# A change to a kernel

A Trainium2 kernel in raw Bass for eight cores. Each change is traced through the code before it is run; then its result is given, and at the end why.

## The inputs

From the reference program:

~~~python
D_MODEL = 1024
BATCH = 8
SEQ = 2048
DEPTH = 1
DEC_BATCH = 128
DEC_SEQ = 8
PAST_LEN = 16384
PAGE_SIZE = 128
MIX_DIM = D_MODEL
CONV_DIM = MIX_DIM // 2
CONV_HEADS = 8
CONV_W = 3
POOL_DIM = MIX_DIM - CONV_DIM
POOL_WINDOWS = (2, 4, 8, 16)
POOL_GROUPS = len(POOL_WINDOWS)
POOL_GDIM = POOL_DIM // POOL_GROUPS
POOL_HIST = max(POOL_WINDOWS) - 1
IN_DIM = 3 * CONV_DIM + POOL_DIM
D_FF = 2816
EPS = 1e-6
kernel_name = "hybrid_conv_pool_macaron_decode_step"
def setup_inputs(seed: int = 0) -> dict:
    key = jax.random.key(seed)
    ks = jax.random.split(key, 24)
    f = jnp.float32
    nrm = lambda k, shape, s: jax.random.normal(k, shape, f) * s
    return {
        "x_prompt": nrm(ks[0], (BATCH, SEQ, D_MODEL), 1.0),
        "x_sample": nrm(ks[1], (DEC_BATCH, DEC_SEQ, D_MODEL), 1.0),
        "state_conv": nrm(ks[2], (DEC_BATCH, CONV_W - 1, CONV_DIM), 0.5),
        "state_pool": nrm(ks[3], (DEC_BATCH, POOL_HIST, POOL_DIM), 1.0),
        "norm_ffn1": 1.0 + nrm(ks[4], (D_MODEL,), 0.05),
        "ffn1_gate": nrm(ks[5], (D_MODEL, D_FF), D_MODEL ** -0.5),
        "ffn1_up": nrm(ks[6], (D_MODEL, D_FF), D_MODEL ** -0.5),
        "ffn1_down": nrm(ks[7], (D_FF, D_MODEL), D_FF ** -0.5),
        "norm_mix": 1.0 + nrm(ks[8], (D_MODEL,), 0.05),
        "w_in": nrm(ks[9], (D_MODEL, IN_DIM), D_MODEL ** -0.5),
        "conv_w": nrm(ks[10], (CONV_W, CONV_DIM), CONV_W ** -0.5),
        "pool_w": nrm(ks[11], (POOL_GROUPS, POOL_GDIM, POOL_GDIM), POOL_GDIM ** -0.5),
        "pool_scale": 1.0 + nrm(ks[12], (POOL_DIM,), 0.05),
        "w_out": nrm(ks[13], (MIX_DIM, D_MODEL), MIX_DIM ** -0.5),
        "norm_ffn2": 1.0 + nrm(ks[14], (D_MODEL,), 0.05),
        "ffn2_gate": nrm(ks[15], (D_MODEL, D_FF), D_MODEL ** -0.5),
        "ffn2_up": nrm(ks[16], (D_MODEL, D_FF), D_MODEL ** -0.5),
        "ffn2_down": nrm(ks[17], (D_FF, D_MODEL), D_FF ** -0.5),
        "norm_final": 1.0 + nrm(ks[18], (D_MODEL,), 0.05),
    }
~~~

## The kernel

This version passes the check below. Parts that the changes do not touch are left out, as marked.

~~~python
import numpy as np
from collections import namedtuple
from contextlib import ExitStack
import concourse.bass as bass
import concourse.mybir as mybir
from concourse.bass_utils import run_bass_kernel_spmd
F32 = mybir.dt.float32
BF16 = mybir.dt.bfloat16
ALU = mybir.AluOpType
AF = mybir.ActivationFunctionType
NCORES = 8
D = 1024
DFF = 2816
KC = 8
TP = 2048
TS = 128
NTOK = TP + TS
NT = 17
SSEQ = 16
ST = 8
CONVD = 512
POOLD = 512
EPS = 1e-6
WINDOWS = (2, 4, 8, 16)
NPAIR = 11
STANDARD = frozenset((0, 11, 22, 33, 43))
BLOCKS = [[0], [1, 2], [3, 4], [5, 6], [7, 8], [9, 10]]
NHP = 2
MIX_ORDER = [0, 1, 2, 3, 4, 5, 6, 8, 7]
GU = namedtuple("GU", "n P jj tok0 N")
PR = namedtuple("PR", "n P mat m")
VV = namedtuple("VV", "P mat")
VC = namedtuple("VC", "P mat x")
MU = namedtuple("MU", "P x")
WC = namedtuple("WC", "P mat k")
TC = namedtuple("TC", "h k")
SG = namedtuple("SG", "n P")
DN = namedtuple("DN", "m blk tt dh")
DL = namedtuple("DL", "m blk i c0 N")
SQ = namedtuple("SQ", "n tt")
HP = namedtuple("HP", "n tt gi")
TR = namedtuple("TR", "n tt p")
FN = namedtuple("FN", "n tt")
FS = namedtuple("FS", "n tt")
WARM = namedtuple("WARM", "k")
PM = namedtuple("PM", "n g pr")
CV = namedtuple("CV", "n g i")
CA = namedtuple("CA", "n g i")
TB = namedtuple("TB", "n g i")
HL = namedtuple("HL", "n g i")
PX = namedtuple("PX", "n g pr")
HI = namedtuple("HI", "n g gi")
MP = namedtuple("MP", "n g pr")
CB = namedtuple("CB", "n g i")
PW = namedtuple("PW", "n g pr")
DT = namedtuple("DT", "n g gi")
WO = namedtuple("WO", "n g ti dh")
LW = namedtuple("LW", "P pch")
LM = namedtuple("LM", "what")
LD = namedtuple("LD", "what")
GB = namedtuple("GB", "k i")
def mix_tiles(g):
    return [16] if g == 8 else [2 * g, 2 * g + 1]
def spread(core, fill, lo, hi):
    out = []
    done = 0
    for i, c in enumerate(core):
        out.append(c)
        want = 0 if i < lo else len(fill) if i >= hi - 1 else (i - lo + 1) * len(fill) // (hi - lo)
        while done < want:
            out.append(fill[done])
            done += 1
    return out + fill[done:]
def pass_tiles(h):
    return list(range(8)) if h % 2 == 0 else list(range(8, 17))
class Plan:
    def __init__(self):
# ... lines 78 to 80 left out
        self.tr = 0
        self.mul_of = {}
        self.mul_at = {}
        self.prod_of = {}
# ... lines 85 to 90 left out
        self.pw_of = {}
        self.tail = []
        self.pending = []
        self.start()
        for h in (0, 1):
            self.half(h)
        self.n_prod1 = self.count.get(PR, 0)
        self.last_down(1)
        self.add((LD, "zero"))
        self.mixer()
        for h in (2, 3):
            self.half(h)
    def num(self, kind):
        self.count[kind] = self.count.get(kind, 0) + 1
        return self.count[kind] - 1
    def add(self, *us):
        for u in us:
            self.put(u)
    def put(self, u):
        kind = u[0]
        if kind in (VV, VC, MU, WC, TC, WARM, LW, LM, LD, GB):
            self.units.append(kind(*u[1:]))
            return
        if kind is PR:
            P, mat, m = u[1:]
            if m == 3:
                self.seq_of[P, mat] = len(self.seq_of)
            self.units.append(PR(self.num(PR), P, mat, m))
            self.prod_of[P, mat, m] = self.count[PR]
        elif kind is GU:
            self.units.append(GU(self.num(GU), *u[1:]))
            self.mul_of[u[1]] = self.count[GU]
            for tt in range(u[3] // 128, (u[3] + u[4]) // 128):
                self.mul_at[u[1], tt] = self.count[GU]
        elif kind is SG:
            self.sg_of[u[1]] = self.num(SG)
            self.units.append(SG(self.sg_of[u[1]], u[1]))
        elif kind in (DN, DL):
            self.units.append(kind(self.num(DN), *u[1:]))
            for P in u[1]:
                self.down_of[P] = self.count[DN]
        elif kind in (SQ, FS):
            self.norm_of[u[1]] = self.num(SQ)
            self.units.append(kind(self.norm_of[u[1]], u[1]))
        elif kind in (HP, FN):
# ... lines 136 to 143 left out
    def start(self):
        def gu(q, jj):
            return (GU, 0, jj, 256 * q, 256)
        def norm(tt):
            return (SQ, tt), (HP, tt, 0)
        self.add((GB, 0, 0), (WARM, 8), *norm(0), *norm(1))
        self.add((TR, 0, True), (TR, 1, True), (WARM, 2), *norm(2))
        self.add(gu(0, 0), (SQ, 3), (HP, 3, 0), (TR, 2, True))
        self.add(gu(0, 1), (TR, 3, True), *norm(4), (LW, 1, "g"))
        self.add(gu(1, 0), *norm(5), (TR, 4, True), (LW, 1, "u"))
        self.add(gu(1, 1), (TR, 5, True), *norm(6), (LW, 0, "d"))
        self.add(gu(2, 0), (TR, 6, True), *norm(7))
        self.add(gu(2, 1), (TR, 7, True), (LW, 2, "g"))
        self.add(gu(3, 0), gu(3, 1))
    def downs(self, h, pairs):
        blk = tuple(11 * h + p for p in pairs)
        return [(DN, blk, tt, dh) for tt in pass_tiles(h) for dh in range(2)]
    def strassen(self, P):
        core = [(PR, P, 0, 3), (PR, P, 0, 4), *self.tail, (PR, P, 0, 1), (PR, P, 0, 5), (VV, P, 0), (PR, P, 0, 2),
                (PR, P, 1, 3), (PR, P, 1, 4), (PR, P, 0, 6), (PR, P, 0, 7), (VC, P, 0, 22), (VC, P, 0, 11),
                (PR, P, 1, 1), (PR, P, 1, 5), (VV, P, 1), (MU, P, 12), (PR, P, 1, 2), (MU, P, 21)]
        self.tail = [(PR, P, 1, 6), (PR, P, 1, 7), (VC, P, 1, 22), (VC, P, 1, 11)]
        return core
    def standard(self, P, tok):
        core = [(GU, P, jj, tok + 512 * k, 512) for k in range(2) for jj in range(2)]
        core[1:1] = self.tail
        self.tail = []
        return core
    def half(self, h):
        B = NPAIR * h
        tok = 128 * pass_tiles(h)[0]
        h_strassen = any(B + q not in STANDARD for q in range(NPAIR))
        for p in range(NPAIR):
            P = B + p
            if P in STANDARD:
                core = self.standard(P, tok) if P else []
            else:
                core = self.strassen(P)
            if h % 2:
                core.append((SG, P))
            downs = self.pending
            if p % 2:
                n = len(downs) // 2 if p == 1 else len(downs) * 5 // 8
                downs, self.pending = downs[:n], downs[n:]
            else:
                self.pending = []
            if P == 43:
                self.finish(downs + core)
                return
            if p == 0:
                n = len([u for u in core if u[0] is not SG])
                core = spread(core[:n], downs[:11], n - 4, n) + core[n:] + downs[11:]
            elif p > 1 and p % 2 == 0:
                if P in STANDARD:
                    core = downs + core
                else:
                    core = spread(core, downs, 0, core.index((PR, P, 1, 5)))
            else:
                lo = core.index((PR, P, 1, 3)) if p > 1 and P not in STANDARD else 0
                core = spread(core, downs, lo, len(core) - 1)
            sums = []
            if p == 0 and h_strassen:
                i = max([k for k, u in enumerate(core) if u[0] is GU] + [-1]) + 1
                j = max(i - 4, 0)
                core[j:i] = [(TC, h, k) for k in range(3)] + core[j:i] + [(TC, h, k) for k in range(3, 5 + h % 2)]
            if p < 10 and (P + 1 not in STANDARD or (P + 1) % NPAIR and h_strassen):
                sums += [(WC, P + 1, mat, k) for k in ((5, 2) if P + 1 in STANDARD else (5, 2, 1, 7, 6))
                         for mat in range(2)]
            if p == 0:
                core = spread(core, sums, len(core) // 2, len(core) + 1)
            else:
                core = spread(core, sums, 4, len(core) - 2)
            core = spread(core, self.steps(h, p), 4, len(core) - 4)
            if P + 2 <= 43 and P not in (20, 21):
                late = [(LW, P + 2, "g"), (LW, P + 2, "u")]
                if P == 0:
                    late = [late[1], (LW, 1, "d"), (LW, 2, "d")]
                if P in STANDARD:
                    core += late
                else:
                    core.insert(next(k for k, u in enumerate(core) if u[:4] == (PR, P, 0, 5)), late[0])
                    core.insert(next(k for k, u in enumerate(core) if u[:4] == (PR, P, 1, 1)) + 1, late[1])
            if P == 20:
                core.append((LM, "early"))
            elif P == 21:
                i = 2 if P in STANDARD else next(k for k, u in enumerate(core) if u[:4] == (PR, P, 0, 5))
                core[i:i] = [(LM, "i0"), (LM, "i1")]
                core += self.tail
                self.tail = []
                core += [(LM, "i3p")]
            self.add(*core)
            blk = [b for b in BLOCKS if b[-1] == p]
            if blk:
                self.pending = self.downs(h, blk[0]) + [(LW, B + q + 3, "d") for q in blk[0]
                                                        if B + q + 3 <= 43 and B + q + 3 not in (22, 23, 24)]
    def steps(self, h, p):
        out = []
        if h == 0 and 1 <= p <= 9:
            out = [(SQ, p + 7), (HP, p + 7, 0), (TR, p + 7, False)]
        elif h == 1 and 1 <= p <= 8:
            out = [(SQ, p - 1), (HP, p - 1, 1), (TR, p - 1, False)]
            if p == 1:
                out = [(GB, 1, 1), (LD, "gbc2")] + out
        elif h == 2 and p == 0:
            out = [(SQ, 15), (HP, 14, 0), (TR, 14, False), (HP, 15, 0), (TR, 15, False)]
        elif h == 3 and 1 <= p <= 8:
            out = [(FS, p - 1), (FN, p - 1)]
            if p == 1:
                out = [(GB, 3, 1)] + out
        return out
    def finish(self, core):
        gu = [u for u in core if u[0] is GU]
        i = core.index(gu[2])
        rest = [u for u in core[i:] if u[0] is GU]
        sg = [u for u in core if u[0] is SG]
        self.add(*core[:i], *sg)
        downs = [u for u in self.downs(3, BLOCKS[-1])]
        first = downs[0:8]
        self.add(rest[0], *first[0:4], rest[1])
        order = first[4:] + downs[8:16]
        later = []
        k = 0
        for tt in (8, 9):
            later += [(k + 1, (FS, tt)), (k + 3, (FN, tt))]
            k += 1
        for j, u in enumerate(order):
            self.add(u)
            if u[3] == 1:
# ... lines 272 to 275 left out
        for w in later:
            self.add(w[1])
        for i, (c0, n) in enumerate(((0, 512), (512, 256), (768, 256))):
            self.add((DL, downs[0][1], i, c0, n))
    def last_down(self, h):
        core = self.pending
        self.pending = []
        self.add(*core)
    def conv(self, g, i):
        self.cv_of[g, i] = self.count.get(CV, 0)
        self.add((CV, g, i))
    def behind(self, g, i, *kinds):
        for kind in kinds:
            self.units.append(kind(self.cv_of[g, i], g, i))
    def halo(self, g, i):
        if g != 8:
            self.units.append(HL(4 * g + i, g, i))
    def pool_in(self, g, pr):
        self.pw_of[g, pr] = self.count.get(PW, 0)
        self.add((PW, g, pr))
    def pool_copy(self, g, pr):
        self.units.append(PX(self.pw_of[g, pr], g, pr))
    def mean(self, g, gi):
        n = self.num(DT)
        self.units.extend([DT(n, g, gi), HI(n, g, gi)])
    def maps(self, g):
        n = self.count.get(PM, 0)
        self.add((PM, g, 0), (PM, g, 1))
        self.units.extend([MP(n, g, 0), MP(n + 1, g, 1)])
        self.pm_of[g] = n + 2
    def out(self, g, ti, dh):
        self.add((WO, g, ti, dh))
        self.wo_of[g] = self.count[WO]
    def mixer(self):
        for k, g in enumerate(MIX_ORDER):
            before = MIX_ORDER[k - 1] if k else None
            tiles = mix_tiles(before) if k else []
            late = [8 + 3 * k + j for j in range(3)] if k < 3 else []
            final = k == len(MIX_ORDER) - 1
            if k == 0:
                self.halo(g, 0)
# ... lines 317 to 321 left out
            if k == 0:
                self.add((LM, "o"), (LD, "mixer_in"))
            if k and not final:
                self.pool_in(g, 0)
            self.behind(g, 0, CA, TB)
            if late:
                self.add((SQ, late[0]))
            if k and not final:
                self.pool_copy(g, 0)
            self.halo(g, 1)
            self.behind(g, 0, CB)
            if k and not final:
                self.pool_in(g, 1)
            self.conv(g, 1)
            if k:
                self.mean(g, 0)
            self.behind(g, 1, CA, TB)
            if late:
                self.add((HP, late[0], 1), (TR, late[0], False), (SQ, late[1]))
            if k:
                self.pool_copy(g, 1)
# ... lines 343 to 345 left out
            if k:
# ... lines 347 to 352 left out
                self.mean(g, 3)
            if len(tiles) > 1:
                self.out(before, 1, 0)
            if len(tiles) > 1:
                self.out(before, 1, 1)
            if late:
                self.add((HP, late[1], 1), (TR, late[1], False), (SQ, late[2]))
            self.conv(g, 2)
            if k == 0:
                self.pool_in(g, 0), self.pool_in(g, 1)
            if len(tiles) > 1:
                self.add((SQ, tiles[1]))
            self.behind(g, 2, CA, TB)
            if late:
                self.add((HP, late[2], 1), (TR, late[2], False))
            if k:
                self.add((HP, tiles[0], 0), (TR, tiles[0], False))
# ... lines 370 to 376 left out
            self.behind(g, 3, CA, TB)
            if len(tiles) > 1:
                self.add((HP, tiles[1], 0), (TR, tiles[1], False))
            self.behind(g, 3, CB)
            self.maps(g)
            if not final and MIX_ORDER[k + 1] != 8:
                self.halo(MIX_ORDER[k + 1], 0)
            if g == 8:
# ... lines 385 to 393 left out
def build_nc():
    nc = bass.Bass("TRN2", target_bir_lowering=False)
    def din(name, shape):
        return nc.dram_tensor(name, list(shape), F32, kind="ExternalInput").ap()
    def dout(name, shape):
        return nc.dram_tensor(name, list(shape), F32, kind="ExternalOutput").ap()
# ... lines 400 to 423 left out
    xres = nc.alloc_sbuf_tensor("xres", [128, NT, D], F32)
    hT = nc.alloc_sbuf_tensor("hT", [128, KC, NTOK], BF16)
    W = nc.alloc_sbuf_tensor("wts", [128, 24 * 1024], BF16)
    TX = nc.alloc_sbuf_tensor("tx", [128, 3072], F32)
    TXS = nc.alloc_sbuf_tensor("txs", [128, 512], F32)
    AT = nc.alloc_sbuf_tensor("at", [128, 3072], F32)
    aTs = nc.alloc_sbuf_tensor("ats", [128, 3, 2, 128], BF16)
    SCR = nc.alloc_sbuf_tensor("scr", [128, 4096], F32)
    hp = nc.alloc_sbuf_tensor("hp", [128, NHP, D], BF16)
    junk = nc.alloc_sbuf_tensor("junk", [128, D], BF16)
    gbc = nc.alloc_sbuf_tensor("gbc", [128, 2, D], F32)
    stt = nc.alloc_sbuf_tensor("stt", [128, 32], F32)
    nhalf = nc.alloc_sbuf_tensor("nhalf", [128, 1], F32)
    deps = nc.alloc_sbuf_tensor("deps_t", [128, 1], F32)
    cw = nc.alloc_sbuf_tensor("cw", [128, 16], F32)
    rc = nc.alloc_sbuf_tensor("rc", [128, 16], F32)
# ... lines 440 to 443 left out
    def sbuf(k):
        return SCR[:, 512 * k:512 * k + 512]
    def scratch(P, mat):
        k = 2 * (plan.seq_of[P, 0] // 2 % 2) if mat == 0 else 6
        return sbuf(k), sbuf(k + 1)
# ... lines 449 to 465 left out
    ps = [nc.alloc_psum_tensor("ps%d" % b, [128, 512], F32) for b in range(8)]
    plan = Plan()
    units = plan.units
    ffn_w = ((ffn1_gate, ffn1_up, ffn1_down), (ffn2_gate, ffn2_up, ffn2_down))
    CELL = {("p", i): 10 + i for i in range(4)}
    CELL.update({("o", i): 16 + i for i in range(8)})
    for i, cells in enumerate(((0, 1, 2), (3, 4, 5), (6, 14, 15), (7, 8, 9))):
        CELL.update(zip((("B", i), ("C", i), ("u", i)), cells))
    def cell(nm, i):
        return W[:, CELL[nm, i] * 1024:(CELL[nm, i] + 1) * 1024]
    def slot_no(P, mat):
        return (2 * P + mat) % 5 if P < 22 else (2 * (P - 23) + mat) % 5
    def w_base(P, mat):
        return (10 + 2 * mat) * 1024 if P == 22 else 3584 * slot_no(P, mat)
    def raw(P, mat):
        return W[:, w_base(P, mat):w_base(P, mat) + 2048].rearrange("p (j k f) -> p j k f", j=2, k=8)
    def blkw(P, mat, k):
        return W[:, w_base(P, mat) + 512 * k:w_base(P, mat) + 512 * (k + 1)]
    def wd(P):
        return W[:, 18432 + 2048 * (P % 3):18432 + 2048 * (P % 3 + 1)].rearrange("p (j d) -> p j d", j=2)
    W_OF = {1: 4, 2: 5, 3: 0, 4: 3, 5: 6, 6: 2, 7: 1}
    W_SUM = {1: (0, 3, ALU.add, 4), 2: (2, 3, ALU.add, 5), 5: (0, 1, ALU.add, 6), 6: (0, 2, ALU.subtract, 2),
             7: (3, 1, ALU.subtract, 1)}
    W_ORDER = (5, 2, 1, 7, 6)
    def tok_blk(h, k, half):
        t0 = 128 * pass_tiles(h)[0] + 512 * half
        return hT[:, 4 * k:4 * k + 4, t0:t0 + 512]
    def rhs_of(h, m):
        if m in (1, 6, 7):
            return tx[:, (1, 6, 7).index(m), :, :]
        return {2: tok_blk(h, 0, 0), 3: tok_blk(h, 0, 1), 4: tok_blk(h, 1, 0), 5: tok_blk(h, 1, 1)}[m]
    def stat(n, j):
        return stt[:, (n % 4) * 4 + j:(n % 4) * 4 + j + 1]
    def geom(g):
        if g == 8:
            return True, TP, TS, SSEQ, ST, 15
        return False, g * 256, 256, 1, 256, 16
    def v3(ap, s):
        return ap.rearrange("p (s t) -> p s t", s=s)
    def psh(h):
        return ps[h][:, 0:256]
    def p_ext(g, gi):
        if g == 8:
            return pexts[:, gi, :].rearrange("p (s e) -> p s e", s=SSEQ)
        return pext[:, gi, :].rearrange("p (s e) -> p s e", s=1)
    def v_ext(g, n, i):
        if g == 8:
            return vexts[:, i, :].rearrange("p (s e) -> p s e", s=SSEQ)
        return vext[:, n % 2, :].rearrange("p (s e) -> p s e", s=1)
    PB = (4, 7)
# ... lines 516 to 522 left out
    LASTMIX = plan.count[CV]
# ... lines 524 to 532 left out
    TC_NO = {}
    for u in units:
        if type(u) is TC:
            TC_NO[u.h, u.k] = len(TC_NO) + 1
    WC_NO = {}
    for u in units:
# ... lines 539 to 541 left out
    for u in units:
        if type(u) in (DN, WO, DL):
            res_no[u] = len(res_no) + 1
    res_at = {}
    done_of = {}
    for u in units:
        if type(u) in (DN, WO):
            tt = u.tt if type(u) is DN else mix_tiles(u.g)[u.ti]
            done_of[tt] = res_no[u]
        elif type(u) in (SQ, FS):
# ... lines 552 to 554 left out
    for u in units:
        if type(u) in (DN, WO, DL):
# ... lines 557 to 559 left out
            seen_bank[bk] = res_no[u]
    mixbase = {g: k for k, g in enumerate(MIX_ORDER)}
    with ExitStack() as es:
        def sem(name):
            return es.enter_context(nc.semaphore(name))
        s_id, s_gate, s_up, s_down, s_tr = sem("s_id"), sem("s_gate"), sem("s_up"), sem("s_down"), sem("s_tr")
        s_prod, s_sample = sem("s_prod"), sem("s_sample")
        s_cub, s_pin, s_map, s_out = sem("s_cub"), sem("s_pin"), sem("s_map"), sem("s_out")
        a_silu, a_sq, a_tr = sem("a_silu"), sem("a_sq"), sem("a_tr")
        a_copy, a_s12, a_s11, a_sam = sem("a_copy"), sem("a_s12"), sem("a_s11"), sem("a_sam")
        a_c, a_b, a_tb, a_halo, a_keep = sem("a_c"), sem("a_b"), sem("a_tb"), sem("a_halo"), sem("a_keep")
        a_pext, a_hist, a_map, a_last = sem("a_pext"), sem("a_hist"), sem("a_map"), sem("a_last")
        v_init, v_mul, v_res, v_norm, v_tr = sem("v_init"), sem("v_mul"), sem("v_res"), sem("v_norm"), sem("v_tr")
        v_v, v_c, v_mp, v_mc, v_sam = sem("v_v"), sem("v_c"), sem("v_mp"), sem("v_mc"), sem("v_sam")
        v_tc, v_wc = sem("v_tc"), sem("v_wc")
        v_cu, v_conv, v_mix, v_mean, v_gbc, v_last = (sem("v_cu"), sem("v_conv"), sem("v_mix"), sem("v_mean"),
                                                      sem("v_gbc"), sem("v_last"))
# ... lines 577 to 595 left out
        for u in units:
            if type(u) is LW:
                mat = "gud".index(u.pch)
                key = ("d", u.P % 3) if mat == 2 else slot_no(u.P, mat)
                if u.P == 22 and mat < 2:
# ... lines 601 to 616 left out
        def hp_slot(n):
            return hp[:, hp_no[n] % NHP, :]
        def wait_hp_free(e, n):
            k = hp_no[n] - NHP
            if k >= 0 and order_hp[k] in tr_unit:
                o = order_hp[k]
                if tr_unit[o].p is None:
                    e.wait_ge(q_tr[tr_wait[o][0]], tr_wait[o][1])
                else:
                    e.wait_ge(s_tr, tr_unit[o].p + 1)
        def wait_hT(e, n):
            if tr_unit[n].p is None:
                e.wait_ge(q_tr[tr_wait[n][0]], tr_wait[n][1])
            elif tr_unit[n].p % 2 == 0:
                e.wait_ge(a_tr, tr_unit[n].p // 2 + 1)
            else:
                e.wait_ge(v_tr, tr_unit[n].p // 2 + 1)
        def wait_used(e, P, mat):
            if mat == 2:
                e.wait_ge(s_down, plan.down_of[P])
            elif P in STANDARD:
                e.wait_ge((s_gate, s_up)[mat], plan.mul_of[P])
            else:
                e.wait_ge(s_prod, products[P, mat, 7])
            if mat < 2 and P in plan.sg_of:
                e.wait_ge(s_sample, plan.sg_of[P] + 1)
        def wait_raw(e, P, mat):
            if P == 0 and mat < 2:
                e.wait_ge(q_piece["gu"[mat], 0], 16)
                e.wait_ge(q_piece["gu"[mat], 1], 16)
            elif P == 22 and mat < 2:
                e.wait_ge(q_p22[mat], 16)
            elif mat == 2:
                e.wait_ge(q_wd[P % 3], 16 * loads_of[P, 2])
            else:
                e.wait_ge(q_ring[slot_no(P, mat)], 16 * loads_of[P, mat])
        @block.sync
        def _(e):
            def load_x(tt):
                e.dma_start(out=xres[:, tt, :], in_=xp[tt * 128:(tt + 1) * 128, :] if tt < 16 else xs[:, :]).then_inc(
                    q_x[tt], 16)
            def load_gbc(k, i, g_ap):
                e.dma_start(out=gbc[:, i, :], in_=g_ap.partition_broadcast(128)).then_inc(q_gbc[k], 16)
# ... lines 660 to 672 left out
            for u in units:
# ... lines 674 to 677 left out
                elif type(u) is LD and u.what == "gbc2":
                    e.wait_ge(v_norm, max(hp_no[k] for k in norm1_no.values()) + 1)
                    load_gbc(2, 0, norm_ffn2)
                elif type(u) is LD and u.what == "gbc3":
                    e.wait_ge(v_norm, max(hp_no[k] for k in normm_no.values()) + 1)
                    load_gbc(3, 1, norm_final)
                elif type(u) is LD and u.what == "mixer_in":
# ... lines 685 to 707 left out
        def _(e):
            def load(src, dst, done):
                e.dma_start(out=dst, in_=src.rearrange("j p f -> p j f")).then_inc(done, 16)
            def cells(c0, n):
                return W[:, c0 * 1024:(c0 + n) * 1024].rearrange("p (j f) -> p j f", j=n)
            def piece(pch, j):
                mat = "gu".index(pch)
                load(ffn_w[0][mat][j:j + 1], W[:, w_base(0, mat) + 1024 * j:w_base(0, mat) + 1024 * (j + 1)].rearrange(
                    "p (j f) -> p j f", j=1), q_piece[pch, j])
            def pair_load(P, mat):
                p = P % NPAIR
                src = ffn_w[P // 22][mat][2 * p:2 * p + 2]
                if mat == 2:
                    load(src, wd(P), q_wd[P % 3])
                else:
                    load(src, W[:, w_base(P, mat):w_base(P, mat) + 2048].rearrange("p (j f) -> p j f", j=2),
                         q_p22[mat] if P == 22 else q_ring[slot_no(P, mat)])
            def root(n):
                e.wait_ge(a_sq, n + 1)
                e.tensor_tensor(out=stat(n, 1), in0=stat(n, 0), in1=deps[:, :], op=ALU.add).then_inc(p_add, 1)
                e.wait_ge(p_add, n + 1)
                e.tensor_tensor(out=stat(n, 2), in0=stat(n, 1), in1=nhalf[:, :], op=ALU.pow).then_inc(p_root, 1)
# ... lines 730 to 746 left out
            for u in units:
                if type(u) in (SQ, FS) and u.n > 3:
                    root(u.n)
                elif type(u) is LW:
                    mat = "gud".index(u.pch)
                    if mat == 2 and u.P in (22, 23, 24):
                        e.wait_ge(s_out, plan.count[WO])
                    elif u.P == 23:
                        e.wait_ge(s_cub, 3 * LASTMIX)
                    elif u.P == 24:
                        e.wait_ge(s_gate, plan.mul_of[22])
                        e.wait_ge(s_up, plan.mul_of[22])
                    elif before_in[u.P, mat] is not None:
                        if u.P == 25 and mat == 0:
                            e.wait_ge(s_out, plan.count[WO])
# ... lines 762 to 774 left out
                    wait_used(e, 21, 0)
                    wait_used(e, 21, 1)
                    load(w_in[3:12:4], cells(7, 3), q_mix[3])
                    load(w_in[12:16], cells(10, 4), q_mixp)
                elif type(u) is LM and u.what == "o":
                    e.wait_ge(s_down, DN1)
                    e.wait_ge(v_sam, SG1)
                    load(w_out[0:8], cells(16, 8), q_mixo)
                elif type(u) is LM and u.what == "first2":
                    e.wait_ge(s_pin, plan.count[PW])
                    pair_load(22, 0)
                    pair_load(22, 1)
                elif type(u) is LD and u.what == "mixer_in":
                    e.wait_ge(s_down, DN1)
                    e.dma_start(out=poolw[:, :, :], in_=pool_w.rearrange("p (g d) -> p g d", g=4)).then_inc(q_pool, 16)
                elif type(u) is PR and u.m == 4:
                    q = plan.seq_of[u.P, u.mat]
                    s3, s4 = scratch(u.P, u.mat)
                    e.wait_ge(a_copy, 2 * q + 2)
                    e.tensor_tensor(out=s3, in0=s3, in1=s4, op=ALU.add).then_inc(p_w, 1)
                elif type(u) is WC and u.mat == 0:
                    a, b, op, o = W_SUM[u.k]
                    wait_raw(e, u.P, 0)
                    if u.k in (6, 7):
                        e.wait_ge(p_wc, WC_NO[u.P, 0, 2 if u.k == 6 else 5])
                    e.tensor_tensor(out=blkw(u.P, 0, o), in0=blkw(u.P, 0, a), in1=blkw(u.P, 0, b),
                                    op=op).then_inc(p_wc, 1)
                elif type(u) is PW:
                    sample, tok0, N, S, T, H = geom(u.g)
                    L = H + T
                    for gi in (2 * u.pr, 2 * u.pr + 1):
                        w = WINDOWS[gi]
                        cur = p_ext(u.g, gi)
                        bufs = [v3(Sa[:, 0:S * L], S), v3(Sb[:, 0:S * L], S)]
                        fin = v3(wsum[:, gi, 0:N], S)
                        e.wait_ge(a_pext, 4 * mixbase[u.g] + gi + 1)
                        if sums:
                            e.wait_ge(p_sum, sums)
                        lo, sh, k = 0, 1, 0
                        while 2 * sh < w:
                            e.tensor_tensor(out=bufs[k % 2][:, :, lo + sh:L], in0=cur[:, :, lo + sh:L],
                                            in1=cur[:, :, lo:L - sh], op=ALU.add).then_inc(p_sum, 1)
                            sums += 1
                            e.wait_ge(p_sum, sums)
                            cur = bufs[k % 2]
                            lo, sh, k = lo + sh, 2 * sh, k + 1
                        if mixbase[u.g]:
                            e.wait_ge(v_mean, dt_no[MIX_ORDER[mixbase[u.g] - 1], gi] + 1)
                        e.tensor_tensor(out=fin, in0=cur[:, :, H:L], in1=cur[:, :, H - sh:L - sh],
                                        op=ALU.add).then_inc(p_sum, 1)
                        sums += 1
            for i in range(3):
                e.wait_ge(a_last, i + 1)
                e.tensor_tensor(out=stt[:, 19 + i:20 + i], in0=stt[:, 16 + i:17 + i],
                                in1=deps[:, :] if i == 0 else stt[:, 18 + i:19 + i], op=ALU.add).then_inc(p_last, 1)
                e.wait_ge(p_last, i + 1)
            e.tensor_tensor(out=stt[:, 22:23], in0=stt[:, 21:22], in1=nhalf[:, :], op=ALU.pow).then_inc(p_last, 1)
        sum_of = {}
        k = 0
        for u in units:
            if type(u) is PW:
                for gi in (2 * u.pr, 2 * u.pr + 1):
                    k += gi + 1
                    sum_of[u.g, gi] = k
        @block.scalar
        def _(e):
            e.wait_ge(p_init, 1)
            e.activation(out=stt[:, 31:32], in_=nhalf[:, :], func=AF.Silu)
            strassen_before = 0
            standard_before = 0
            for u in units:
                if type(u) in (SQ, FS):
                    if u.n < NT:
                        e.wait_ge(q_x[u.tt], 16)
                    else:
                        e.wait_ge(v_res, res_at[u.n])
# ... lines 851 to 854 left out
                    e.activation(out=junk[:, :], in_=xres[:, u.tt, :], func=AF.Square,
                                 accum_out=stat(u.n, 0)).then_inc(a_sq, 1)
                elif type(u) is TR and u.p is not None and u.p % 2 == 0:
                    e.wait_ge(s_tr, u.p + 1)
                    e.activation(out=hT[:, :, u.tt * 128:(u.tt + 1) * 128],
                                 in_=ps[tr_bank[0]][:, :].bitcast(BF16).rearrange("p (a b) -> p a b", a=KC),
                                 func=AF.Copy).then_inc(a_tr, 1)
                elif type(u) is GU:
                    e.wait_ge(s_gate, u.n + 1)
                    if u.n >= 2:
                        e.wait_ge(v_mul, u.n - 1)
# ... lines 866 to 873 left out
                elif type(u) is PR and u.m in (3, 4):
                    q = plan.seq_of[u.P, u.mat]
                    S = q // 2
# ... lines 877 to 884 left out
                    e.activation(out=scratch(u.P, u.mat)[u.m - 3], in_=ps[2 * u.mat + u.m - 3][:, :],
                                 func=AF.Copy).then_inc(a_copy, 1)
                elif type(u) is PR and u.mat == 0 and u.m in (5, 2):
                    S = plan.seq_of[u.P, 0] // 2
# ... lines 889 to 895 left out
                    if x:
                        strassen_before = 2 * S + 2
                elif type(u) is VC and u.mat == 0:
                    q = plan.seq_of[u.P, 0]
                    buf = scratch(u.P, 0)[u.x == 22]
# ... lines 901 to 919 left out
                elif type(u) is CV:
                    N = geom(u.g)[2]
# ... lines 922 to 925 left out
                elif type(u) is TB:
# ... lines 927 to 937 left out
                    e.activation(out=v3(tb, S), in_=ve[:, :, 2:2 + T], func=AF.Copy,
                                 scale=cw[:, u.i * 3 + 2:u.i * 3 + 3]).then_inc(a_tb, 1)
                    if not sample:
                        e.activation(out=vhalo[:, u.i, :], in_=ve[:, 0, T:T + 2], func=AF.Copy).then_inc(a_keep, 1)
                elif type(u) is PX:
                    sample, tok0, N, S, T, H = geom(u.g)
                    e.wait_ge(s_pin, u.n + 1)
# ... lines 945 to 958 left out
                elif type(u) is MP:
                    N = geom(u.g)[2]
# ... lines 961 to 982 left out
        def _(e):
# ... lines 984 to 991 left out
            def wait_aT(P):
                if P - 3 in plan.down_of:
                    e.wait_ge(s_down, plan.down_of[P - 3])
                if P in (22, 23, 24):
                    e.wait_ge(q_st[0], 16)
                    e.wait_ge(q_st[1], 16)
            for u in units:
# ... lines 999 to 1002 left out
                elif type(u) is HP:
# ... lines 1004 to 1006 left out
                    e.scalar_tensor_tensor(out=hp_slot(u.n), in0=xres[:, u.tt, :], scalar=stat(u.n, 2),
                                           in1=gbc[:, u.gi, :], op0=ALU.mult, op1=ALU.mult).then_inc(v_norm, 1)
                elif type(u) is TR and u.p is not None and u.p % 2 == 1:
                    e.wait_ge(s_tr, u.p + 1)
                    e.tensor_copy(out=hT[:, :, u.tt * 128:(u.tt + 1) * 128],
                                  in_=ps[tr_bank[1]][:, :].bitcast(BF16).rearrange("p (a b) -> p a b", a=KC)
                                  ).then_inc(v_tr, 1)
                elif type(u) is GU:
                    t0 = u.tok0 % 1024
                    e.wait_ge(a_silu, u.n + 1)
                    e.wait_ge(s_up, u.n + 1)
                    wait_aT(u.P)
                    e.tensor_tensor(out=aT[:, u.P % 3, u.jj, t0:t0 + u.N], in0=sbuf(4 + u.n % 2)[:, 0:u.N],
                                    in1=ps[2 * (u.n % 2) + 1][:, 0:u.N], op=ALU.mult).then_inc(v_mul, 1)
                elif type(u) is TC:
                    tiles = [t for t in pass_tiles(u.h) if u.k == 5 or t < 16]
                    norms = norm1_no if u.h < 2 else norm2_no
                    for tt in tiles:
                        wait_hT(e, norms[tt])
                    if u.k < 3 and (11 * u.h - 1, 1, 7) in products:
                        e.wait_ge(s_prod, products[11 * u.h - 1, 1, 7])
                    if u.h == 2:
                        e.wait_ge(s_out, plan.count[WO])
                        e.wait_ge(q_st[2], 16)
                    if u.k in (3, 4):
                        e.wait_ge(s_gate, plan.mul_of[11 * u.h])
                        e.wait_ge(s_up, plan.mul_of[11 * u.h])
                        e.wait_ge(v_tc, TC_NO[u.h, 2])
                    b11, b12 = tok_blk(u.h, 0, 0), tok_blk(u.h, 0, 1)
                    b21, b22 = tok_blk(u.h, 1, 0), tok_blk(u.h, 1, 1)
                    if u.k == 5:
                        b1, b2 = hT[:, 0:4, TP:NTOK], hT[:, 4:8, TP:NTOK]
                        e.tensor_tensor(out=txs[:, 0, :, :], in0=b1, in1=b2, op=ALU.subtract)
                        e.tensor_tensor(out=txs[:, 1, :, :], in0=b2, in1=b1, op=ALU.subtract).then_inc(v_tc, 1)
                    else:
                        out, in0, in1, op = ((tx[:, 0, :, :], b11, b22, ALU.add), (tx[:, 1, :, :], b11, b12, ALU.add),
                                             (tx[:, 2, :, :], b21, b22, ALU.add), (b12, b12, b22, ALU.subtract),
                                             (b21, b21, b11, ALU.subtract))[u.k]
                        e.tensor_tensor(out=out, in0=in0, in1=in1, op=op).then_inc(v_tc, 1)
                elif type(u) is WC and u.mat == 1:
                    a, b, op, o = W_SUM[u.k]
                    wait_raw(e, u.P, 1)
                    if u.k in (6, 7):
                        e.wait_ge(v_wc, WC_NO[u.P, 1, 2 if u.k == 6 else 5])
                    e.tensor_tensor(out=blkw(u.P, 1, o), in0=blkw(u.P, 1, a), in1=blkw(u.P, 1, b),
                                    op=op).then_inc(v_wc, 1)
                elif type(u) is VV:
                    q = plan.seq_of[u.P, u.mat]
                    s3 = scratch(u.P, u.mat)[0]
# ... lines 1056 to 1058 left out
                elif type(u) is VC:
# ... lines 1060 to 1069 left out
                    if u.mat == 1:
                        S = q // 2
# ... lines 1072 to 1076 left out
                elif type(u) is MU:
                    S = plan.seq_of[u.P, 1] // 2
# ... lines 1079 to 1172 left out
        def _(e):
            def warm(k):
                for _ in range(8 * k):
                    e.matmul(ps[5][:, 0:128], lhsT=idb[:, :], rhs=idb[:, :], start=True, stop=True)
            def wait_down_weights(blk):
                for P in blk:
                    wait_raw(e, P, 2)
# ... lines 1180 to 1184 left out
            for u in units:
                if type(u) is WARM:
                    warm(u.k)
                elif type(u) is TR and u.p is not None:
                    e.wait_ge(v_norm, hp_no[u.n] + 1)
                    if u.p >= 2:
# ... lines 1191 to 1198 left out
                    ins.then_inc(s_tr, 1)
                elif type(u) is GU:
                    norms = norm1_no if u.P < 22 else norm2_no
                    if u.jj == 0:
                        for tt in range(u.tok0 // 128, (u.tok0 + u.N) // 128):
                            wait_hT(e, norms[tt])
                    for mat, done, freed in ((0, s_gate, a_silu), (1, s_up, v_mul)):
                        bank = 2 * (u.n % 2) + mat
                        if u.P == 0:
# ... lines 1208 to 1228 left out
                elif type(u) is PR:
# ... lines 1230 to 1237 left out
                    if u.m in (1, 6, 7, 3, 4):
                        e.wait_ge(v_tc, TC_NO[h, {1: 0, 6: 1, 7: 2, 3: 3, 4: 4}[u.m]])
                    if u.m in (3, 4):
                        if u.mat in last_q:
                            e.wait_ge(v_c, 2 * last_q[u.mat] + 2)
                        e.wait_ge(a_silu, standard)
                        e.wait_ge(v_mul, standard)
                    elif u.m == 1:
                        if q:
                            e.wait_ge(v_v, q)
                        else:
                            e.wait_ge(a_tr, 4)
                        if samples:
                            e.wait_ge(v_sam, samples)
                        if u.P >= 22:
                            e.wait_ge(a_map, 4 * len(MIX_ORDER))
                        strassen += 1
                        last_q[u.mat] = q
                    elif u.m in (5, 2):
                        e.wait_ge(a_copy, 2 * q + (1 if u.m == 5 else 2))
                    elif u.mat == 0:
                        e.wait_ge(a_s12, q + (1 if u.m == 7 else 2))
                    else:
                        e.wait_ge(v_mp, q - 1 + (1 if u.m == 7 else 2))
                    for k in range(4):
                        ins = e.matmul(ps[bank][:, :],
                                       lhsT=blkw(u.P, u.mat, W_OF[u.m])[:, 128 * k:128 * (k + 1)],
                                       rhs=rhs_of(h, u.m)[:, k, :], start=(u.m in (3, 4, 1) and k == 0),
                                       stop=(k == 3), skip_group_check=True)
                    ins.then_inc(s_prod, 1)
                elif type(u) is SG:
                    norms = norm1_no if u.P < 22 else norm2_no
                    wait_hT(e, norms[16])
                    if strassen:
                        e.wait_ge(v_v, strassen)
                    if samples:
                        e.wait_ge(v_sam, samples)
                    if u.P >= 22:
                        e.wait_ge(a_map, 4 * len(MIX_ORDER))
                    B1, B2 = hT[:, 0:4, TP:NTOK], hT[:, 4:8, TP:NTOK]
                    if u.P not in STANDARD:
                        e.wait_ge(v_tc, TC_NO[u.P // NPAIR, 5])
                    for mat in range(2):
                        if u.P in STANDARD:
                            wait_raw(e, u.P, mat)
                        else:
                            e.wait_ge((p_wc, v_wc)[mat], WC_NO[u.P, mat, 2])
                            e.wait_ge((p_wc, v_wc)[mat], WC_NO[u.P, mat, 5])
                        for j in range(2):
                            c0 = 256 * mat + 128 * j
                            for kc in range(KC):
                                if u.P in STANDARD:
                                    w, t = raw(u.P, mat)[:, j, kc, :], hT[:, kc, TP:NTOK]
                                elif kc < 4:
# ... lines 1292 to 1300 left out
                elif type(u) in (DN, DL):
# ... lines 1302 to 1305 left out
                    else:
                        for P in u.blk:
                            if P in STANDARD:
                                e.wait_ge(v_mul, plan.mul_at[P, tt])
                            else:
# ... lines 1311 to 1316 left out
                    mm = [(P, j) for P in u.blk for j in range(2)]
                    for k, (P, j) in enumerate(mm):
                        if tt == 16:
                            a = aTs[:, P % 3, j, :]
                        else:
                            a = aT[:, P % 3, j, tt % 8 * 128:(tt % 8 + 1) * 128]
                        ins = e.matmul(ps[bank_of[u]][:, 0:n], lhsT=a, rhs=wd(P)[:, j, c0:c0 + n], start=(k == 0),
                                       stop=(k == len(mm) - 1))
                    ins.then_inc(s_down, 1)
                elif type(u) is CV:
                    sample, tok0, N, S, T, H = geom(u.g)
                    for tt in mix_tiles(u.g):
                        if u.i == 0:
                            wait_hT(e, normm_no[tt])
                    for j, nm in enumerate(("C", "u", "B")):
                        c = 3 * u.n + j
                        h = c % 4
# ... lines 1334 to 1346 left out
                        ins.then_inc(s_cub, 1)
                elif type(u) is PW:
                    sample, tok0, N, S, T, H = geom(u.g)
                    if u.n < 2:
# ... lines 1351 to 1391 left out
_NC_CACHE = {}
def kernel(x_prompt, x_sample, state_conv, state_pool,
# ... lines 1394 to 1398 left out
    def by_column(w):
        w = f32(w)
        return np.ascontiguousarray(w.reshape(KC, 128, w.shape[1] // 128, 128).transpose(2, 1, 0, 3)).reshape(-1, 128, D)
    def by_row(w):
        return f32(w).reshape(-1, 128, D)
# ... lines 1404 to 1411 left out
    def by_channel(s, width):
        s = s.reshape(SSEQ, -1, 4, 128).transpose(3, 2, 0, 1)
        s = np.pad(s, ((0, 0), (0, 0), (0, 0), (0, width - s.shape[3])))
        return np.ascontiguousarray(s).reshape(128, 4 * SSEQ * width)
    in_maps = []
    for c in range(NCORES):
# ... lines 1418 to 1422 left out
        in_maps.append(m)
    if "nc" not in _NC_CACHE:
        _NC_CACHE["nc"] = build_nc()
    nc = _NC_CACHE["nc"]
# ... lines 1427 to 1440 left out
~~~

## The check

Each version is built for the chip and then run in the instruction-level simulator with its race detector on. The run must end, and the outputs must be finite and agree with the reference within bounds. A version can fail by a data race, a semaphore race, a deadlock, NaN or inf, wrong values, a read of memory that it has not written, or a refusal by the build. The simulator fills memory that was never written with NaN and refuses most reads of bytes that still belong to an earlier tile.

## Change 1, to the kernel above

~~~diff
--- before.py
+++ after.py
@@ -159,9 +159,9 @@
         blk = tuple(11 * h + p for p in pairs)
         return [(DN, blk, tt, dh) for tt in pass_tiles(h) for dh in range(2)]
     def strassen(self, P):
-        core = [(PR, P, 0, 3), (PR, P, 0, 4), *self.tail, (PR, P, 0, 1), (PR, P, 0, 5), (VV, P, 0), (PR, P, 0, 2),
-                (PR, P, 1, 3), (PR, P, 1, 4), (PR, P, 0, 6), (PR, P, 0, 7), (VC, P, 0, 22), (VC, P, 0, 11),
-                (PR, P, 1, 1), (PR, P, 1, 5), (VV, P, 1), (MU, P, 12), (PR, P, 1, 2), (MU, P, 21)]
+        core = [(PR, P, 0, 4), (PR, P, 0, 3), (PR, P, 0, 1), *self.tail, (PR, P, 0, 5), (VV, P, 0), (PR, P, 0, 2),
+                (PR, P, 1, 4), (PR, P, 1, 3), (PR, P, 1, 1), (PR, P, 0, 6), (PR, P, 0, 7), (VC, P, 0, 22),
+                (VC, P, 0, 11), (PR, P, 1, 5), (VV, P, 1), (MU, P, 12), (PR, P, 1, 2), (MU, P, 21)]
         self.tail = [(PR, P, 1, 6), (PR, P, 1, 7), (VC, P, 1, 22), (VC, P, 1, 11)]
         return core
     def standard(self, P, tok):
@@ -192,20 +192,20 @@
                 return
             if p == 0:
                 n = len([u for u in core if u[0] is not SG])
-                core = spread(core[:n], downs[:11], n - 4, n) + core[n:] + downs[11:]
+                core = spread(core[:n], downs[:11], n - 3, n) + core[n:] + downs[11:]
             elif p > 1 and p % 2 == 0:
                 if P in STANDARD:
                     core = downs + core
+                elif p == 2:
+                    core = spread(core, downs, 1, len(core) - 1)
                 else:
                     core = spread(core, downs, 0, core.index((PR, P, 1, 5)))
+            elif p == 1 and P not in STANDARD:
+                core = downs[:2] + spread(core, downs[2:], 0, len(core) - 1)
             else:
-                lo = core.index((PR, P, 1, 3)) if p > 1 and P not in STANDARD else 0
+                lo = core.index((PR, P, 1, 3)) if P not in STANDARD else 0
                 core = spread(core, downs, lo, len(core) - 1)
             sums = []
-            if p == 0 and h_strassen:
-                i = max([k for k, u in enumerate(core) if u[0] is GU] + [-1]) + 1
-                j = max(i - 4, 0)
-                core[j:i] = [(TC, h, k) for k in range(3)] + core[j:i] + [(TC, h, k) for k in range(3, 5 + h % 2)]
             if p < 10 and (P + 1 not in STANDARD or (P + 1) % NPAIR and h_strassen):
                 sums += [(WC, P + 1, mat, k) for k in ((5, 2) if P + 1 in STANDARD else (5, 2, 1, 7, 6))
                          for mat in range(2)]
@@ -214,6 +214,10 @@
             else:
                 core = spread(core, sums, 4, len(core) - 2)
             core = spread(core, self.steps(h, p), 4, len(core) - 4)
+            if p == 0 and h_strassen:
+                self.token_sums(h, core)
+            elif p == 1 and h_strassen and h % 2:
+                core.insert(4, (TC, h, 5))
             if P + 2 <= 43 and P not in (20, 21):
                 late = [(LW, P + 2, "g"), (LW, P + 2, "u")]
                 if P == 0:
@@ -222,7 +226,7 @@
                     core += late
                 else:
                     core.insert(next(k for k, u in enumerate(core) if u[:4] == (PR, P, 0, 5)), late[0])
-                    core.insert(next(k for k, u in enumerate(core) if u[:4] == (PR, P, 1, 1)) + 1, late[1])
+                    core.insert(next(k for k, u in enumerate(core) if u[:4] == (PR, P, 1, 5)) + 1, late[1])
             if P == 20:
                 core.append((LM, "early"))
             elif P == 21:
@@ -236,6 +240,16 @@
             if blk:
                 self.pending = self.downs(h, blk[0]) + [(LW, B + q + 3, "d") for q in blk[0]
                                                         if B + q + 3 <= 43 and B + q + 3 not in (22, 23, 24)]
+    def token_sums(self, h, core):
+        gus = [k for k, u in enumerate(core) if u[0] is GU]
+        if not gus:
+            core[0:0] = [(TC, h, k) for k in (0, 2, 4, 1, 3)]
+            return
+        core.insert(gus[3] + 1, (TC, h, 3))
+        core.insert(gus[3], (TC, h, 1))
+        core.insert(gus[2] + (gus[3] - gus[2]) // 2 + 1, (TC, h, 4))
+        core.insert(gus[2], (TC, h, 2))
+        core.insert(gus[1] + (gus[2] - gus[1]) // 2 + 1, (TC, h, 0))
     def steps(self, h, p):
         out = []
         if h == 0 and 1 <= p <= 9:
~~~

### Trace

1. Hunks in order.
- `strassen`: products 4 and 3 swap for both matrices; product 1 moves before `*self.tail` for mat 0, and before (0,6),(0,7) for mat 1. Touches `ps` banks 0 to 3, the M1 bank, SCR, `a_copy`, `p_w`, `v_v`, `s_prod`.
- `half`, spreads: down units start one place later at p == 0, with new placements at p == 1 and p == 2.
- `half`: the old TC placement goes; `token_sums` replaces it, and `(TC, h, 5)` moves to pair 1 of odd passes. Touches `tx`, `txs`, hT, `v_tc`.
- The up-weight load moves from after (1,1) to after (1,5): weight ring.
- `token_sums`: order 0, 2, 4, 1, 3, either in front (no GU) or among the GUs.

2. Numbering under the swap. `seq_of` is set in `put` when `m == 3`, but the engine blocks read it only after the plan is built, so q is unchanged: `(1,0)` is 0 and `(1,1)` is 1. `prod_of` is keyed by (P, mat, m) and counts in issue order. Both follow the new order by themselves.

3. GpSimd under the swap. Its branch is `type(u) is PR and u.m == 4`, with `e.wait_ge(a_copy, 2 * q + 2)` before adding s3 and s4. It now meets that unit before the product 3 unit. Can it block what it waits for? Products 3 and 4 use `W_OF` blocks 0 and 3, which are raw blocks; no WC output feeds them. The wait for both copies still covers both inputs of the add.

4. Token sums, h = 0. `standard` is not called for P = 0, so core has no GU and the order is TC 0, 2, 4, 1, 3, numbered 1 to 5. PE waits by `TC_NO[h, {1: 0, 6: 1, 7: 2, 3: 3, 4: 4}[u.m]]`, so product 4 waits for 3, product 3 for 5 and product 1 for 1. The keys follow the new positions. TC 4 overwrites b21, whose other reader is TC 2, number 2; its wait `TC_NO[u.h, 2]` covers that one. TC 3 overwrites b12, read by TC 1, now number 4, and its wait is still only for number 2. Both run on VectorE, whose queue is strict FIFO per the Trainium skill's PSUM page, but no semaphore covers this write after read. The printed lines do not show how the detector treats it; it stays a lesser doubt.

5. Token sums, h = 1, P = 11. Core before the sums is GU0, the tail's four units, GU1, GU2, GU3, so n = 8. With lo = 5 and hi = 8 over 11 downs, the targets are 3, 7, 11: three downs follow GU1, four follow GU2, four follow GU3. The GUs stand at 0, 5, 9, 14. TC 4 goes in at 9 + 2 + 1 = 12, so two downs lie between TC 4 and GU3. TC 4 waits on VectorE for `plan.mul_of[11 * u.h]`, which is GU3 on PE. Can PE reach GU3? GU3 reuses the banks of GU1, whose multiply precedes TC 4. The two downs need bank releases from earlier downs; `bank_of` is left out, so the exact bank count is not printed. No cycle follows from the printed lines.

6. Token sums, h = 2. Steps add HP 14 and HP 15 on VectorE, with `(TR, ..., False)`; the PE branch takes only `u.p is not None`. GU3 has jj = 1 and takes no `wait_hT`. HP behind TC 4 therefore does not hold PE back from GU3.

7. `(TC, h, 5)` at pair 1. SG of P = 12 waits `TC_NO[u.P // NPAIR, 5]`, and SG is appended after the products while TC 5 is inserted at index 4. P = 11 is standard and reads hT directly, so nothing earlier needs `txs`.

8. Product 1 moved ahead of the tail. Its wait is `e.wait_ge(v_v, q)`. For (1,1), q = 1, met by VV of (1,0), which stands earlier on VectorE. That VV depends on products 4, 3 and 1 of mat 0, all earlier on PE, so moving product 1 closes no loop.

9. Which bank does product 5 write? ScalarE copies product m from `ps[2 * u.mat + u.m - 3]`, so mat 0 has M3 in ps[0] and M4 in ps[1]. The matmul has `start=(u.m in (3, 4, 1) and k == 0)`, so product 5 accumulates onto an existing sum. Weights and tokens fix which: M3 uses block 0 with b12 - b22, M5 uses blocks 0 + 1 with b22, and C12 = M3 + M5. Likewise C21 = M4 + M2. So product 5 goes on M3's bank and product 2 on M4's. The bank line lies in the left-out range, but this algebra, and the old wait of one copy for product 5, agree.

10. Which copy does product 5 wait for? The unchanged line is `e.wait_ge(a_copy, 2 * q + (1 if u.m == 5 else 2))`. ScalarE walks the units in order with one `.then_inc(a_copy, 1)` per copy.
- Before: for q = 0 the M3 copy makes 1 and the M4 copy makes 2. Product 5 at 1 has M3 copied.
- After: M4's copy makes 1 and M3's copy makes 2. Product 5 at 1 has M4 copied; M3's copy may still be reading ps[0].
- At (1,1), q = 1: product 5 waits for 3, which is M4's copy from ps[3], while M3's copy from ps[2] makes 4.

11. Does anything else order M3's copy before product 5? For P = 1, mat 0, the tail is empty, and PE issues 4, 3, 1, 5 with one down between 1 and 5. Product 1's printed waits here are `a_tr` at 4 and `v_tc`; none comes from this copy. Where a tail exists, its products 6 and 7 wait on `v_mp` at the previous pair's q, earlier work. For mat 1, (0,6) and (0,7) wait on `a_s12`, raised by ScalarE at units (0,5) and (0,2), which precede the mat 1 copies in its stream. Later, VV passes through GpSimd's wait for 2q + 2, but it comes after product 5. The printed lines supply no edge.

12. Does the time taken by product 1 close it? It is four 512-column matmuls, so the copy often ends first, but that is timing only. The Trainium skill's PSUM page says a TensorE write and a ScalarE read on one bank and quadrant at once raise `PSUM_COLLISION` and that PSUM must be semaphore-guarded by bank. If product 5 did get ahead, scratch would hold M3 + M5 instead of M3.

13. Weighing. The token sums and placements follow their keys, apart from the TC 1 / TC 3 doubt. The swapped copies leave every product 5 on a bank that ScalarE may still be reading, at the first Strassen pair and at each later one. An unordered PSUM access is the forecast, ahead of wrong values, which would need the overlap to happen.

Verdict before the run: it fails with a data race (chance of passing: 8 in 100).

### Result

The version failed with a data race.

~~~text
PsumBankConflict: PSUM bank conflict (core 0): Activation READ(ps0) and the earlier PE WRITE(ps0) both use PSUM bank 0, partitions 0-31, and nothing orders them: the earlier instruction is PE instruction #294 and engine Activation is only synchronized with PE instructions through #284.
Prior Instruction I-8064 :  PE Matmult out=[dt.float32@ps0_set:[[512, 128], [1, 512]]] in=[dt.bfloat16@hT_set+15744:[[17408, 128], [1, 512]], dt.bfloat16@wts_set+10624:[[24576, 128], [1, 128]]] start_tensor_calc=False stop_tensor_calc=True tile_size=(128, 128) tile_position=(0, 0)  update:S[s_prod]++1
Current Instruction I-1770 : ACT Activation out=[dt.float32@scr_set:[[4096, 128], [1, 512]]] in=[dt.float32@ps0_set:[[512, 128], [1, 512]], 0, 1, 0] func=ActivationFunctionType.Copy  update:S[a_copy]++1
~~~

## Trying a fix

Step 10: I-8064's weights at 10624 and tokens at 15744 are product 5 of pair 1, mat 0; I-1770 is M3's copy from ps0. Product 5 must wait for `2 * q + 2`, product 2 for `2 * q + 1`. Likewise TC 3 must wait for TC 1.

~~~diff
--- before.py
+++ after.py
@@ -1046,5 +1046,5 @@
                         e.wait_ge(s_gate, plan.mul_of[11 * u.h])
                         e.wait_ge(s_up, plan.mul_of[11 * u.h])
-                        e.wait_ge(v_tc, TC_NO[u.h, 2])
+                        e.wait_ge(v_tc, TC_NO[u.h, 1 if u.k == 3 else 2])
                     b11, b12 = tok_blk(u.h, 0, 0), tok_blk(u.h, 0, 1)
                     b21, b22 = tok_blk(u.h, 1, 0), tok_blk(u.h, 1, 1)
@@ -1269,5 +1269,5 @@
                         last_q[u.mat] = q
                     elif u.m in (5, 2):
-                        e.wait_ge(a_copy, 2 * q + (1 if u.m == 5 else 2))
+                        e.wait_ge(a_copy, 2 * q + (2 if u.m == 5 else 1))
                     elif u.mat == 0:
                         e.wait_ge(a_s12, q + (1 if u.m == 7 else 2))
~~~

Product 5 now follows both copies, and product 2 needs only M4's copy. TC 3 waits for TC 1, number 4, which stands before it on VectorE, so this wait closes no cycle. Left-out waits of the ScalarE copies may still assume that product 3 comes first, and TC 4 waits for GU3 with two downs between them, which could deadlock if the down banks are few. Both seem less likely than a pass. Chance of passing: 77 in 100.

The patched version passed the check.

The pass confirms that the two changed waits leave nothing for the detector to report and close no cycle; the patched version was not run on a chip. The `a_copy` hunk cures the reported fault. It gives up no part of the change, only the overlap of product 5 with M3's copy, which was the fault. The `v_tc` hunk was not tested alone, so its need is not proven. TC 4's wait for GU3 caused no deadlock.

## Why change 1 failed

The deciding rule is the one in the message: a TensorE write and a ScalarE read that use one PSUM bank and quadrant conflict when nothing orders them; by the Trainium skill's PSUM page the two raise `PSUM_COLLISION` on the chip if they overlap, so the bank is to be guarded by a semaphore. Before the change product 3 was issued first, so 2q + 1 on `a_copy` meant M3's copy. On a chip the failing version may end with that error and wrong data; it was not run there.

The trace in hindsight. The forecast was right. Step 10 decided it. Steps 5, 9 and 11 leaned on left-out bank and wait lines; the result settles step 9's bank, since product 5 writes ps0. Step 4's TC 1 / TC 3 doubt did not stop the first run, although product 3 waits for TC number 5 before the reported write. The patched version makes TC 3 wait for TC 1's number, but no run shows that it had to. Step 5's possible block at TC 4 could not be settled by the failure, which came in an earlier pass; the patched version keeps that wait for GU3 and passes, so it does not block.

To carry over. When the issue order of two units that raise one counting semaphore is swapped, recheck every wait for an intermediate count, since that count now names the other event.
